# A change to a kernel

A Trainium2 kernel in raw Bass. Each change is traced through the code before it is run; then its result is given, and at the end why.

## The inputs

From the reference program:

~~~python
D_MODEL = 1024
BATCH = 1
SEQ = 1024
DEPTH = 1
DEC_BATCH = 8
DEC_SEQ = 4
PAST_LEN = 8192
PAGE_SIZE = 128
DN_HEADS = 8
DN_HEAD_DIM = 64
DN_WIDTH = DN_HEADS * DN_HEAD_DIM
QKV_DIM = 3 * DN_WIDTH
CONV_W = 4
DN_CHUNK = 64
S5_GROUP_CH = 16
S5_WIDTH = D_MODEL // 2
S5_GROUPS = S5_WIDTH // S5_GROUP_CH
S5_STATE = 64
IN_COLS = QKV_DIM + DN_WIDTH + 2 * DN_HEADS + S5_WIDTH + 2 * D_MODEL
MOE_GROUPS = 4
EXPERTS_PER_GROUP = 8
N_EXPERTS = MOE_GROUPS * EXPERTS_PER_GROUP
TOP_K = 2
EXPERT_FF = 256
RMS_EPS = 1e-6
L2_EPS = 1e-6
kernel_name = 'hybrid_gdn_s5_hmoe_step'
~~~

The reference program's inputs, by name, type and shape:

~~~text
x_prompt: float32 [1, 1024, 1024]
x_sample: float32 [8, 4, 1024]
state_conv: float32 [1, 8, 3, 1536]
state_delta: float32 [1, 8, 8, 64, 64]
state_ssm_re: float32 [1, 8, 32, 64]
state_ssm_im: float32 [1, 8, 32, 64]
norm_mix_w: float32 [1, 1024]
w_in: float32 [1, 1024, 4624]
conv_w: float32 [1, 4, 1536]
a_log: float32 [1, 8]
dt_bias: float32 [1, 8]
head_norm_w: float32 [1, 64]
w_a_up: float32 [1, 512, 1024]
s5_lambda_re: float32 [1, 32, 64]
s5_lambda_im: float32 [1, 32, 64]
s5_log_step: float32 [1, 32]
s5_b_re: float32 [1, 32, 64, 16]
s5_b_im: float32 [1, 32, 64, 16]
s5_c_re: float32 [1, 32, 16, 64]
s5_c_im: float32 [1, 32, 16, 64]
s5_d: float32 [1, 512]
w_glu: float32 [1, 512, 512]
w_b_up: float32 [1, 512, 1024]
w_o: float32 [1, 1024, 1024]
norm_ffn_w: float32 [1, 1024]
w_router_coarse: float32 [1, 1024, 4]
w_router_fine: float32 [1, 1024, 32]
w_expert_up: float32 [1, 32, 1024, 512]
w_expert_down: float32 [1, 32, 256, 1024]
norm_final_w: float32 [1024]
~~~

## The kernel

This version passes the check below. Parts that the changes do not touch are left out, as marked.

~~~python
from contextlib import ExitStack
import concourse.bass as bass
from concourse import mybir
F32 = mybir.dt.float32
I32 = mybir.dt.int32
ALU = mybir.AluOpType
ACT = mybir.ActivationFunctionType
AX = mybir.AxisListType.X
D = 1024
SEQ = 1024
NB, TS = 8, 4
NS = NB * TS
NT = SEQ + NS
KD = D // 128
TT_ = (NT + 127) // 128
# ... lines 16 to 28 left out
KS = K5 + NB
NG, EG = 4, 8
# ... lines 31 to 38 stand in the diff
KB0 = TBK // L
ARENA = 50020
# ... lines 41 to 50 left out
def hybrid_step(nc, x_p, x_s, st_conv, st_delta, st_re, st_im, norm_mix, w_in, conv_w, a_log, dt_bias, head_norm,
# ... lines 52 to 55 left out
    with ctx:
        def sb(name, shape, dt=F32):
            return ctx.enter_context(nc.sbuf_tensor(name, shape, dt))
        def dram(name, shape, dt=F32):
            return nc.dram_tensor(name, shape, dt, kind="Internal").ap()
# ... lines 61 to 65 left out
        z_d = dram("z_d", (HP, 128, NT))
        gate_d = dram("gate_d", (2, KD, 128, NT))
        kk_d = dram("kk_d", (HP, 2, NC_, C, C))
        t_d = dram("t_d", (HP, 2, NC_, C, C))
        na_d = dram("na_d", (HP, 2, NC_, HC, HC))
        gc_d = dram("gc_d", (H, SEQ))
        beta_d = dram("beta_d", (H, SEQ))
# ... lines 73 to 81 stand in the diff
        head_ones = sb("head_ones", [128, 128])
        head_sel = sb("head_sel", [H, HP, 128])
# ... lines 84 to 90 left out
        def at(off, *dims):
            n = 1
            for d in dims:
                n *= d
            v = arena[:, off:off + n]
            if len(dims) == 2:
                return v.rearrange("p (a b) -> p a b", a=dims[0])
            if len(dims) == 3:
                return v.rearrange("p (a b c) -> p a b c", a=dims[0], b=dims[1])
            return v
        hT = at(0, KD, NT)
        WR = KD * NT
        NWR = 3
# ... lines 104 to 202 left out
        x1 = at(q, TT_, D)
# ... lines 204 to 207 left out
        Y2 = at(q + 4096, 4, NT)
        SQ_AT = 7
        NWE = 3
        WU = [at(o, KD, 2 * FF) for o in (q - 4096, 0, 4096)]
        WD = [at(WR + i * 2048, 2, D) for i in range(NWE)]
        q2 = WR + NWE * 2048
# ... lines 214 to 224 stand in the diff
        h2T = [at(q + i * D, KD, 128) for i in range(2)]
        WRr = at(q + 2048, KD, 36)
        yg = [at(i * D, D) for i in range(2 * TT_)]
        xr = [at(q + 2336 + i * D, D) for i in range(2)]
        h2 = [at(q + 4384 + i * D, D) for i in range(2)]
        yout = [at(q + 4384 + i * D, D) for i in range(4)]
# ... lines 231 to 239 left out
        WB = at(q, D)
        q += D
        off = [q]
        def small(*dims):
            n = 1
            for d in dims:
                n *= d
            off[0] += n
            return at(off[0] - n, *dims)
        lg, lf = small(TT_, NG), small(TT_, NG, EG)
        m4, p4, ohg, sc4 = small(TT_), small(TT_), small(TT_, NG), small(TT_, NG)
        fs, fm, oh8, sc8 = small(TT_, EG), small(TT_, EG), [small(TT_, EG) for _ in range(2)], small(TT_, EG)
        m8, w12, e2 = [small(TT_) for _ in range(2)], [small(TT_) for _ in range(2)], small(TT_)
        E12 = [small(TT_, NG, EG) for _ in range(2)]
        Mt, Pfx, slot, sc32 = small(TT_, E), small(TT_, E), small(TT_, E), small(TT_, E)
# ... lines 255 to 267 stand in the diff
        N1 = sb("N1", [128, 4, HP, NC_])
# ... lines 269 to 273 left out
        st = sb("st", [128, 8])
        P = ctx.enter_context(nc.psum_tensor("P", [128, 8, 512], F32))
# ... lines 276 to 280 left out
        s_w = [sem(f"s_wr{i}") for i in range(NWR)]
        s_job = sem("s_job")
        s_jev = sem("s_jev")
        s_6 = sem("s_6")
# ... lines 285 to 362 left out
        s_wb = sem("s_wb")
# ... lines 364 to 366 left out
        s_h2 = sem("s_h2")
        s_h2d = [sem("s_h2d0"), sem("s_h2d1")]
# ... lines 369 to 375 left out
        s_zid = sem("s_zid")
        s_sct = sem("s_sct")
        s_idn = sem("s_idn")
        s_idx = sem("s_idx")
        s_te = sem("s_te")
        s_yz = sem("s_yz")
        s_wd = [sem(f"s_wd{i}") for i in range(NWE)]
        s_xg = [sem("s_xg0"), sem("s_xg1")]
        s_up = sem("s_up")
        s_ga = sem("s_ga")
        s_ha = sem("s_ha")
        s_dn = sem("s_dn")
        s_yoa = sem("s_yoa")
        s_yov = sem("s_yov")
        s_yod = [sem("s_yod0"), sem("s_yod1")]
# ... lines 391 to 401 left out
        s_hat = sem("s_hat")
        s_xgT6 = sem("s_xgT6")
        s_xgT7 = sem("s_xgT7")
# ... lines 405 to 420 left out
        JOBS = [("u", j) for j in range(4)] + [("z", j) for j in range(4)] + [("g", j) for j in range(8)]
        N_JOBS_S5 = len(JOBS)
        J_W, J_Y = 5, 12
        AB = len(JOBS)
# ... lines 425 to 458 left out
        def expert_tiles(eng, run):
            run(0, E)
            eng.wait_ge(s_te, 1)
            count = eng.value_load(te_i[0:1, NTILE:NTILE + 1], min_val=0, max_val=NTILE)
# ... lines 463 to 466 left out
        X_PARTS, Z_PARTS = 4, 8
# ... lines 468 to 471 left out
        def _(pool):
# ... lines 473 to 490 left out
            pool.sem_inc(s_yz, 1)
# ... lines 492 to 529 left out
            pool.wait_ge(s_yz, 1 + 16 * (X_PARTS + Z_PARTS))
            for p, i in enumerate(WORD):
                n = rows(i)
                pool.wait_ge(s_h2, p + 1)
                pool.wait_ge(s_pos, p + 1)
                if p == TT_ - 1:
# ... lines 536 to 546 stand in the diff
                pool.wait_ge(s_zid, 16)
                for b in range(2):
                    pool.wait_ge(s_h2s[b], H2S[b] + 16 * ((TT_ + 1 - b) // 2))
                for i in range(TT_):
                    n = rows(i)
                    for j in range(2):
                        pool.indirect_dma_start(idx_d, bass.IndirectOffsetOnAxis(ypos_i[0:n, j, i:i + 1], 0),
                                                tokf[0:n, i:i + 1], None).then_inc(s_sct, 16)
                pool.wait_ge(s_idx, 1)
            def run(lo, hi):
                if lo == E:
                    further_rows()
                for i in range(lo, hi):
                    if i >= 2:
# ... lines 561 to 572 stand in the diff
                if p >= GDEPTH and summed_by_pe(p - GDEPTH):
                    pool.wait_ge(s_job, N_JOBS + (p - GDEPTH) // 2 + 1)
                elif p >= GDEPTH:
                    pool.wait_ge(s_acc, (p - GDEPTH) // 2 + 1)
                for j in range(2):
                    pool.indirect_dma_start(yg[2 * i + j][0:n], None, y_d,
# ... lines 579 to 581 left out
        def _(pe):
            n6, n7 = [0], [0]
            def bank6():
                if n6[0]:
                    pe.wait_ge(s_6f, n6[0])
                n6[0] += 1
                return P[:, 6, :]
# ... lines 589 to 593 left out
            def job(n, between=None):
                pe.wait_ge(s_w[n % NWR], w_count(n))
# ... lines 596 to 612 left out
            pe.transpose(bank6()[:, 0:65], PARN[0:65, :], ident[0:65, 0:65]).then_inc(s_6, 1)
            def first_job(j, k0):
                if (j, k0) == (0, 0):
                    pe.wait_ge(s_w[0], w_count(0))
# ... lines 617 to 621 left out
            for i in range(TT_):
# ... lines 623 to 629 left out
                m.then_inc(s_6, 1)
# ... lines 631 to 639 left out
            def discretized():
# ... lines 641 to 645 left out
                m.then_inc(s_6, 1)
# ... lines 647 to 688 left out
            m.then_inc(s_6, 1)
# ... lines 690 to 748 left out
            def samples(m):
                pe.wait_ge(s_vs, m - AB)
                pe.transpose(bank7()[0:NS, 0:128], VS[:, "qkv".index(JOBS[m][0])].rearrange("p t n -> p (t n)"),
                             ident).then_inc(s_7, 1)
# ... lines 753 to 772 left out
            for n in range(AB, N_JOBS_QKV + 2):
                def between(k):
# ... lines 775 to 791 left out
                    if post1(m) and k == (6 if JOBS[m - 1][0] == "v" and JOBS[m][0] == "q" else
                                          5 if JOBS[m][0] == "k" or m == AB + 1 else 7):
                        pe.wait_ge(s_conv, m - AB)
                        pe.transpose(bank7()[0:3 + 3 * NB, 0:128], CV[:, m % 2, :], ident).then_inc(s_7, 1)
# ... lines 796 to 807 left out
            i.then_inc(s_6, 1)
            for n in range(N_JOBS_QKV + 2, N_JOBS):
                hp = n - N_JOBS_QKV - 2
                def decay_rows(k):
                    if hp < HP and k in (0, 2):
                        q = k // 2
                        pe.matmul(bank6()[:, :], head_sel[:, hp, :], gc_row[0:H, 512 * q:512 * q + 512], start=True,
                                  stop=True).then_inc(s_6, 1)
# ... lines 816 to 828 left out
            def first(q):
# ... lines 830 to 839 left out
            for q in range(2 * HP):
# ... lines 841 to 851 left out
                i.then_inc(s_6, 1)
# ... lines 853 to 871 left out
            for c in range(NC_):
# ... lines 873 to 897 left out
                i.then_inc(s_6, 1)
# ... lines 899 to 914 left out
            i.then_inc(s_6, 1)
# ... lines 916 to 936 left out
            def h2_transposed(i):
                n = rows(WORD[i])
                if i == 0:
                    pe.wait_ge(s_wb, 48)
                pe.wait_ge(s_h2, i + 1)
# ... lines 942 to 946 left out
            def router(i):
# ... lines 948 to 952 left out
                m.then_inc(s_6, 1)
            def places(i):
# ... lines 955 to 961 left out
                m.then_inc(s_6, 1)
            for b, o0, count in turned_groups:
# ... lines 964 to 971 left out
                m.then_inc(s_7 if b == 5 else s_6, 1)
# ... lines 973 to 1038 left out
            places(TT_ - 1)
            def gathered(i):
# ... lines 1041 to 1048 stand in the diff
                n = rows(WORD[last])
                pe.wait_ge(s_xg[0], 16)
                pe.wait_ge(s_x1, TT_ - 1)
# ... lines 1052 to 1066 stand in the diff
                pe.wait_ge(s_hat, i + 1)
                pe.wait_ge(s_wd[i % NWE], 16 * (i // NWE + 1))
                if i >= 2:
# ... lines 1070 to 1084 stand in the diff
                    gathered(lo)
                for i in range(lo, hi):
                    pe.wait_ge(s_w[i % NWE], up_count(i))
                    pe.wait_ge(s_xgT6, i + 1)
                    if i >= 2:
                        pe.wait_ge(s_ha, i - 1)
# ... lines 1091 to 1098 stand in the diff
                    if i > lo:
                        down(i - 1)
# ... lines 1101 to 1107 stand in the diff
                pe.wait_ge(s_yov, hi)
            expert_tiles(pe, run)
            pe.wait_ge(s_mix, 2)
            for p, i in enumerate(ORDER):
# ... lines 1112 to 1122 left out
        def _(dve):
            link = Count(dve, s_dve)
            n6 = [0]
            def bank6(b=6):
                n6[0] += 1
                dve.wait_ge(s_6, n6[0])
                return P[:, b, :]
            def read6(ins):
                ins.then_inc(s_6f, 1)
                dve.wait_ge(s_6f, n6[0])
# ... lines 1133 to 1136 left out
            def h_tile(i):
# ... lines 1138 to 1140 left out
                dve.wait_ge(s_6, 2 + i)
# ... lines 1142 to 1192 left out
            bk = bank6()
# ... lines 1194 to 1203 left out
            small = (sq[:, 2, :], sq[:, 3, :])
# ... lines 1205 to 1298 left out
            def y_evict(a):
                if a % 2 == 0:
                    bk = bank6()
                else:
                    dve.wait_ge(s_7, N7_X + a // 2 + 1)
                    bk = P[:, 7, :]
                for b in range(2):
                    g = 2 * a + b
                    ins = dve.scalar_tensor_tensor(Y5[:, g, :], U[:, g, :], Dt[:, g:g + 1], bk[:, b * KS:(b + 1) * KS],
# ... lines 1308 to 1370 left out
            for n in QSTEPS:
# ... lines 1372 to 1374 left out
                if post1(m):
# ... lines 1376 to 1380 left out
                    dve.wait_ge(s_raw, m - AB)
                    sa = acc[:, SEQ:NT].rearrange("p (n t) -> p n t", n=NB)
                    for i in range(1, 4):
# ... lines 1384 to 1386 left out
                        ins = dve.scalar_tensor_tensor(sa, sr[:, :, i:i + TS], wcol, sa, ALU.mult, ALU.add)
# ... lines 1388 to 1390 left out
                    dve.wait_ge(s_conv, m - AB)
                if n == AB + 6:
                    dve.wait_ge(s_gcd, 16 * (2 + 2 * TS + 2))
                    dve.tensor_tensor(NA, gcP[:, 0, :].unsqueeze(2).broadcast_to([128, C, C]),
                                      gcP[:, 0, :].unsqueeze(1).broadcast_to([128, C, C]), ALU.subtract).then_inc(s_pairm, 1)
# ... lines 1396 to 1421 left out
            bk = bank6().rearrange("p (q a b c) -> p q a b c", q=4, a=HP, b=2)
# ... lines 1423 to 1485 left out
            for c in range(NC_):
# ... lines 1487 to 1489 left out
                bk = bank6()
                dve.tensor_tensor(S2[(c + 1) % 2].rearrange("p a b -> p (a b)"), Sd.rearrange("p a b -> p (a b)"),
                                  bk[:, 0:HP * DH], ALU.add).then_inc(s_S, 1)
# ... lines 1493 to 1528 left out
            def router(p):
                i = WORD[p]
                n = rows(i)
                bk = bank6()
                link(dve.tensor_copy(lg[0:n, i, :], bk[0:n, 0:NG]))
                read6(dve.tensor_copy(lf[0:n, i].rearrange("p a b -> p (a b)"), bk[0:n, NG:NG + E]))
            dve.wait_ge(s_io, 1)
# ... lines 1536 to 1542 stand in the diff
                link(dve.scalar_tensor_tensor(scratch, v, top, desf[:, 0:n], ALU.is_equal, ALU.mult))
                link(dve.tensor_reduce(highest, scratch, AX, ALU.max))
                link(dve.tensor_scalar(o, scratch, highest, None, ALU.is_equal))
            def choose(p):
                i = WORD[p]
                c = slice(i, i + 1)
# ... lines 1549 to 1566 left out
                dve.tensor_tensor(upto, Pfx[:, p, :], Mt[:, i, :], ALU.add).then_inc(s_M, 1)
                dve.wait_ge(s_M, p + 1)
# ... lines 1569 to 1575 stand in the diff
                else:
                    link(ins)
                    read6(dve.tensor_copy(cnt, bk[:, E:2 * E]))
                link(dve.tensor_tensor(slot[:, i, :], slot[:, i, :], sc32[:, 0, :], ALU.add))
                if p == TT_ - 1:
                    dve.tensor_scalar(in_first, columns, slot[:, i, 0:1], Mt[:, i, 0:1], ALU.is_equal, ALU.mult).then_inc(s_in, 1)
# ... lines 1582 to 1595 left out
            def normalised(p):
# ... lines 1597 to 1600 left out
                link(dve.reciprocal(st[0:n, a + 3:a + 4], st[0:n, a + 2:a + 3]))
                if p == 0:
                    dve.wait_ge(s_wb, 48)
                if p >= 2:
# ... lines 1605 to 1612 stand in the diff
                bank6()
                read6(dve.tensor_copy(turned_group(o0, count), P[:, b, 0:PAIRED * count]))
# ... lines 1615 to 1647 left out
            dve.tensor_tensor(sc4, lg, bc(m4, NG), ALU.subtract).then_inc(s_ex, 1)
            dve.tensor_tensor(m8[1], m8[1], m8[0], ALU.subtract).then_inc(s_ex, 1)
            dve.wait_ge(s_ex, 2)
            def mixing_weights():
                dve.wait_ge(s_exa, 2)
                link(dve.tensor_reduce(p4, sc4, AX, ALU.add))
                link(dve.tensor_scalar(e2, m8[1], 1.0, None, ALU.add))
                link(dve.tensor_tensor(p4, p4, e2, ALU.mult))
# ... lines 1656 to 1668 stand in the diff
                                       tilef[0:1, t].unsqueeze(2).broadcast_to([1, nt, E]), ALU.is_le))
                link(dve.tensor_reduce(o_te[0:1, t], done, AX, ALU.add))
            def tile_table():
                link(dve.tensor_scalar(o_te[0:1], o_te[0:1], float(E - 1), None, ALU.min))
# ... lines 1673 to 1679 stand in the diff
                link(dve.tensor_reduce(e2, sc32, AX, ALU.add))
                link(dve.tensor_tensor(sc32, g(E12[j]), e_of(before), ALU.mult))
                link(dve.tensor_reduce(y_pos, sc32, AX, ALU.add))
                link(dve.tensor_tensor(y_pos, y_pos, e2, ALU.subtract))
                link(dve.tensor_scalar(y_pos, y_pos, SKIP, None, ALU.subtract))
                link(dve.scalar_tensor_tensor(y_pos, pos[:, j, :], SKIP, y_pos, ALU.is_ge, ALU.mult))
                link(dve.tensor_tensor(y_pos, y_pos, pos[:, j, :], ALU.add))
                link(dve.tensor_copy(ypos_i[:, j, :], y_pos))
            def gathered(i):
# ... lines 1689 to 1718 stand in the diff
                    if i == 4:
                        dve.sem_inc(s_te, 1)
                    if i == 6:
                        for p in range(1, TT_, 2):
                            for j in range(2):
                                m = dve.tensor_scalar(DG[:, 2 * (p // 2) + j, :], ident, w12[j][:, ORDER[p]:ORDER[p] + 1], None,
                                                      ALU.mult)
                        m.then_inc(s_mix, 1)
# ... lines 1727 to 1733 stand in the diff
            expert_tiles(dve, run)
            dve.wait_ge(s_wf, 16)
# ... lines 1736 to 1760 left out
        def _(act):
# ... lines 1762 to 1787 left out
            def evacuate(n, func):
# ... lines 1789 to 1791 left out
                act.activation(blocks3(o[:, 0:NT]), P[:, b:b + NBK, 0:TBK], func).then_inc(s_jev, 1)
# ... lines 1793 to 1801 left out
            for i in range(TT_):
# ... lines 1803 to 1807 left out
                act.activation(xsq[0:n, :], xt[i][0:n, :], ACT.Square, accum_out=st[0:n, a:a + 1]).then_inc(s_xsq, 1)
# ... lines 1809 to 1818 left out
            def u_job(n):
# ... lines 1820 to 1826 left out
                act.activation(o[:, L - TS:L, K5:KS], P[:, b + NBK - 1, TBK - NS:TBK].rearrange("p (n t) -> p t n", t=TS),
                               ACT.Copy).then_inc(s_jev, 1)
# ... lines 1829 to 1832 left out
            bk = bank7()
# ... lines 1834 to 1838 left out
            bk = bank7().rearrange("p (q a c) -> p q a c", q=4, a=8)
# ... lines 1840 to 1887 left out
            bk = bank7()
# ... lines 1889 to 1910 left out
            act.wait_ge(s_job, AB + 1)
# ... lines 1912 to 1917 left out
            act.wait_ge(s_jev, AB + 1)
# ... lines 1919 to 1928 left out
            rows_of = [stage[1][:, 128 * i:128 * i + 128] for i in range(8)]
# ... lines 1930 to 1957 left out
            for n in QSTEPS:
                m = n - 1
                if post1(m):
# ... lines 1961 to 1966 left out
                    last = TBK * (NBK - 1)
# ... lines 1968 to 1970 left out
                    act.activation(sr[:, :, 3:7], P[:, b + NBK - 1, SEQ - last:TBK].rearrange("p (n t) -> p n t", n=NB),
                                   ACT.Copy).then_inc(s_jev, 1)
# ... lines 1973 to 1977 left out
                    act.wait_ge(s_raw, m - AB)
                m = n - 2
                if post1(m):
                    kind, hp = JOBS[m]
                    if kind == "v":
                        src, func = ACC[m % 2], ACT.Silu
                        act.wait_ge(s_conv, m - AB)
# ... lines 1985 to 1990 left out
                    act.activation(VS[:, "qkv".index(kind)].rearrange("p t n -> p n t"),
                                   src[:, SEQ:NT].rearrange("p (n t) -> p n t", n=NB), func).then_inc(s_vs, 1)
                    act.wait_ge(s_vs, m - AB)
# ... lines 1994 to 2010 left out
                if post1(m):
                    bk = bank7()
# ... lines 2013 to 2016 left out
                if post1(m) and JOBS[m][0] != "v":
                    act.wait_ge(s_conv, m - AB)
# ... lines 2019 to 2032 left out
                if post1(m):
                    bk = bank7()
# ... lines 2035 to 2058 left out
            def w_chunk(c):
                act.activation(wT[c % 2].rearrange("p a b -> p (a b)"), bank7()[:, 0:HP * C], ACT.Copy, scale=-1.0).then_inc(s_wT, 1)
                act.wait_ge(s_wT, c + 1)
                act.sem_inc(s_7f, 1)
            def blocks(q):
                act.wait_ge(s_db, q + 1)
                act.activation(Td[q % 2].rearrange("p c i -> p (c i)"), P[:, 2 * (q % 2), :], ACT.Copy).then_inc(s_dr, 1)
# ... lines 2066 to 2078 left out
            for c in range(NC_):
# ... lines 2080 to 2082 left out
                act.activation(QT[:, :, 64 * c:64 * c + 64], P[:, 2 + c % 2, 0:256].rearrange("p (a b) -> p a b", a=HP),
                               ACT.Copy).then_inc(s_oc, 1)
# ... lines 2085 to 2109 left out
            def root_of_squares(p):
# ... lines 2111 to 2114 left out
                if p >= 2:
                    act.wait_ge(s_h2, p - 1)
                act.activation(junk[0:n, :], x1[0:n, i, :], ACT.Square, accum_out=st[0:n, a:a + 1]).then_inc(s_sq3, 1)
# ... lines 2118 to 2134 left out
            act.activation(m8[1], m8[1], ACT.Exp).then_inc(s_exa, 1)
            def gathered(i):
# ... lines 2137 to 2160 stand in the diff
                        down(i - 1)
                down(hi - 1)
            act.wait_ge(s_yz, 1 + 16 * (X_PARTS + Z_PARTS))
            expert_tiles(act, run)
            act.preload_act_table_set("sqrt_and_others")
            for p, i in enumerate(ORDER):
# ... lines 2167 to 2176 left out
                act.activation(JF[0:n, :], o, ACT.Square, accum_out=st[0:n, a:a + 1]).then_inc(s_sqf, 1)
# ... lines 2178 to 2181 left out
        def _(sp):
            def weights(n):
                if n >= NWR:
                    sp.wait_ge(s_job, n - NWR + 1)
                if JOBS[n][0] == "ab":
                    for i in range(2):
                        c = COL_AB + i * H
                        sp.dma_start(wring[n % NWR][:, :, 32 * i:32 * i + H], w_view[:, :, c:c + H]).then_inc(s_w[n % NWR], 16)
                    return
                c = job_col(*JOBS[n])
                sp.dma_start(wring[n % NWR], w_view[:, :, c:c + 128]).then_inc(s_w[n % NWR], 16)
# ... lines 2193 to 2217 left out
            for s in range(L):
# ... lines 2219 to 2230 stand in the diff
            for j in range(4):
                sp.wait_ge(s_y5, j + 1)
                g = slice(8 * j, 8 * j + 8)
# ... lines 2234 to 2241 left out
            for d, (os_, op) in enumerate(((re_s, re_p), (im_s, im_p))):
                sp.dma_start(os_[0].rearrange("n (a b) p -> (n a) (b p)", b=2), FINO[:, d, :]).then_inc(s_out, 16)
                sp.dma_start(op[0, 0].rearrange("(a b) p -> a (b p)", b=2), FINO[0:GA, 2 + d, :]).then_inc(s_out, 16)
            for n in range(N_JOBS_S5, N_JOBS_QKV):
                weights(n)
                if n == AB:
# ... lines 2248 to 2255 stand in the diff
                    sp.dma_start(gc_d, gc_row[0:H, :]).then_inc(s_gcd, 16)
                    sp.dma_start(beta_d, G0[32:32 + H, 0:SEQ]).then_inc(s_gcd, 16)
                    for q, rows_ in enumerate((G1[0:H], G0[32:32 + H])):
                        for t in range(TS):
                            sp.dma_start(gs_d[q, t].rearrange("n h -> h n"), rows_[:, SEQ + t:NT:TS],
# ... lines 2261 to 2338 left out
            for u in range(4, NBK * KD):
# ... lines 2340 to 2342 left out
                if u == 14:
# ... lines 2344 to 2352 stand in the diff
                    sp.wait_ge(s_x1, p - 1)
                src = x_p[0, 128 * i:128 * i + 128, :] if i < 8 else x_s.rearrange("b t d -> (b t) d")
# ... lines 2355 to 2362 stand in the diff
                if p >= 1:
                    t = WORD[p - 1]
                    sp.wait_ge(s_h2, p)
                    sp.dma_start(h2_d[128 * t:128 * t + rows(t), :], h2[(p - 1) % 2][0:rows(t), :]).then_inc(s_h2s[(p - 1) % 2], 16)
            sp.wait_ge(s_half, HALF)
            expert_up(1, 1)
            t = WORD[TT_ - 1]
# ... lines 2370 to 2376 stand in the diff
                e = i if i < E else sp.value_load(te_i[0:1, i:i + 1], min_val=0, max_val=E - 1)
                expert_up(e, b)
                sp.wait_ge(s_dn, i - NWE + 1)
                expert_down(e, b)
            for b in range(2):
                sp.wait_ge(s_xg[b], 16)
            sp.wait_ge(s_wt, TT_)
            expert_up(2, 2)
            sp.wait_ge(s_xgT6, 1)
            sp.wait_ge(s_xgT7, 1)
            expert_down(2, 2)
# ... lines 2388 to 2394 stand in the diff
                    sp.dma_start(WF, norm_final.rearrange("(a d) -> a d", a=1).broadcast_to([128, D])).then_inc(s_wf, 16)
            expert_tiles(sp, run)
            for p, i in enumerate(ORDER):
# ... lines 2398 to 2400 left out
            for b in range(4):
# ... lines 2402 to 2407 stand in the diff
        'w_router_coarse', 'w_router_fine', 'w_expert_up', 'w_expert_down', 'norm_final_w']
_OUTS = [(1, SEQ, D), (NB, TS, D), (1, 1, 3, QKV), (1, 1, H, DH, DH), (1, 1, G, P5), (1, 1, G, P5),
# ... lines 2410 to 2425 left out
~~~

## The check

Each version is built for the chip and then run in the instruction-level simulator with its race detector on. The run must end, and the outputs must be finite and agree with the reference within bounds. A version can fail by a data race, a semaphore race, a deadlock, NaN or inf, wrong values, a read of memory that it has not written, or a refusal by the build. The simulator fills memory that was never written with NaN and refuses most reads of bytes that still belong to an earlier tile.

## Change 1, to the kernel above

~~~diff
--- before.py
+++ after.py
@@ -31,8 +31,10 @@
 E = NG * EG
 FF = 256
 EPS = 1e-6
-NTILE = (2 * NT + E * 127) // 128
+RT, STRIP = 96, 32
+NSTRIP = RT // STRIP
 TGROUP = 4
+NTILE = E + TGROUP * -(-((2 * NT + E * (RT - 1)) // RT - E) // TGROUP)
 CONV_ROWS = 4 * 12
 NBK = 3
 TBK = NT // NBK
@@ -73,9 +75,9 @@
         gs_d = dram("gs_d", (2, TS, NB, H))
         qs_d = dram("qs_d", (3, TS, NB, DN))
         h2_d = dram("h2_d", (NT, D))
-        x_d = dram("x_d", (E * 128, D))
-        idx_d = dram("idx_d", (NTILE * 128, 1))
-        y_d = dram("y_d", (NTILE * 128, D))
+        x_d = dram("x_d", (E * RT, D))
+        idx_d = dram("idx_d", (NTILE * RT, 1))
+        y_d = dram("y_d", (NTILE * RT, D))
         os_d = dram("os_d", (TS, NB, DN))
         shift_id = sb("shift_id", [128, 128 + (L - 1) * GC])
         ident = shift_id[:, 0:128]
@@ -214,11 +216,11 @@
         xg = [at(q2 + i * D, D) for i in range(2)]
         xg_first = at(WR + NWE * 2048 - 2048, D)
         first_banks = (2, 3)
-        xgT = [at(q2 + 2048 + i * D, KD, 128) for i in range(2)]
-        yo = [at(q2 + 4096 + i * D, D) for i in range(2)]
+        xgT = [at(q2 + 2048 + i * D, KD, RT) for i in range(2)]
+        yo = [at(q2 + 4096 + i * D, D - FF) for i in range(2)]
         gact = [at(q2 + 6144 + i * FF, FF) for i in range(2)]
         hact = [at(q2 + 6656 + i * FF, FF) for i in range(2)]
-        hactT = [at(q2 + 7168 + i * 256, 2, 128) for i in range(2)]
+        hactT = [at(q2 + 7168 + i * 256, 2, RT) for i in range(2)]
         assert q2 + 7680 <= q - 4096
         JF = at(q - 4096, D)
         q += 9216
@@ -255,13 +257,14 @@
         tot, tiles, incl, before, cnt, e_slot = [small(E) for _ in range(6)]
         zero = sb("zero", [128, 128])
         te_i = sb("te_i", [1, NTILE + 1], I32)
-        NOV = NTILE - E
+        NOV, OWN = NTILE - E, 3
+        assert NOV % OWN == 0 and NOV // OWN <= TT_
         SKIP = 8192.0
         pos, y_pos = small(2, TT_), small(TT_)
         pos_i, ypos_i, idx_i, tok_i, des_i = [small(n).bitcast(I32) for n in (2 * TT_, 2 * TT_, NTILE, TT_, NTILE)]
         pos_i = pos_i.rearrange("p (a b) -> p a b", a=2)
         ypos_i = ypos_i.rearrange("p (a b) -> p a b", a=2)
-        tokf, desf, tilef, idx_n, o_te = small(TT_), small(EG), small(NTILE), small(128)[0:NTILE], small(NOV)
+        tokf, desf, tilef, idx_n, o_te = small(TT_), small(EG), small(NTILE), small(RT)[0:NTILE], small(NOV)
         assert off[0] <= ARENA, off[0]
         PX = sb("PX", [128, 4, 2, C])
         columns, in_first = [PX[:, i].rearrange("p a b -> p (a b)") for i in range(2)]
@@ -536,11 +539,11 @@
                     pool.wait_ge(s_xg[0], 16)
                 for j in range(2):
                     pool.indirect_dma_start(x_d, bass.IndirectOffsetOnAxis(pos_i[0:n, j, i:i + 1], 0), h2[p % 2][0:n, :],
-                                            None, bounds_check=E * 128 - 1, oob_is_err=False).then_inc(s_h2d[p % 2], 16)
+                                            None, bounds_check=E * RT - 1, oob_is_err=False).then_inc(s_h2d[p % 2], 16)
                 if p == TT_ - 2:
                     for b in range(2):
                         pool.wait_ge(s_h2d[b], 32 * ((TT_ - b) // 2))
-                    pool.dma_start(xg_first, x_d[0:128, :]).then_inc(s_xg[0], 16)
+                    pool.dma_start(xg_first[0:RT], x_d[0:RT, :]).then_inc(s_xg[0], 16)
             for b in range(2):
                 pool.wait_ge(s_h2d[b], 32 * ((TT_ + 1 - b) // 2))
             def further_rows():
@@ -561,12 +564,12 @@
                         pool.wait_ge(s_xgT7, i - 1)
                         pool.wait_ge(s_xgT6, i - 1)
                     if 0 < i < E:
-                        pool.dma_start(xg[i % 2], x_d[128 * i:128 * i + 128, :]).then_inc(s_xg[i % 2], 16)
+                        pool.dma_start(xg[i % 2][0:RT], x_d[RT * i:RT * i + RT, :]).then_inc(s_xg[i % 2], 16)
                     elif i >= E:
-                        pool.indirect_dma_start(xg[i % 2], None, h2_d, bass.IndirectOffsetOnAxis(idx_i[:, i:i + 1], 0)
+                        pool.indirect_dma_start(xg[i % 2][0:RT], None, h2_d, bass.IndirectOffsetOnAxis(idx_i[0:RT, i:i + 1], 0)
                                                 ).then_inc(s_xg[i % 2], 16)
                 for b in range(2):
-                    pool.wait_ge(s_yod[b], 16 * hi // 2)
+                    pool.wait_ge(s_yod[b], 32 * hi // 2)
             expert_tiles(pool, run)
             for p, i in enumerate(ORDER):
                 n = rows(i)
@@ -1041,8 +1044,8 @@
                 pe.wait_ge(s_xg[i % 2], 16 * (i // 2 + 1))
                 for bank, s_b, k0 in ((bank6(), s_6, 0), (bank7(), s_7, 4)):
                     for k in range(4):
-                        m = pe.transpose(bank[:, k * 128:k * 128 + 128], xg[i % 2][:, (k0 + k) * 128:(k0 + k + 1) * 128],
-                                         ident)
+                        m = pe.transpose(bank[:, k * RT:k * RT + RT], xg[i % 2][0:RT, (k0 + k) * 128:(k0 + k + 1) * 128],
+                                         ident[0:RT, 0:RT])
                     m.then_inc(s_b, 1)
             def first_gathered():
                 last = TT_ - 1
@@ -1052,15 +1055,15 @@
                 banks = [P[:, b, :] for b in first_banks]
                 for bank, k0 in zip(banks, (0, 4)):
                     for k in range(4):
-                        pe.matmul(bank[:, k * 128:k * 128 + 128], xg_first[:, (k0 + k) * 128:(k0 + k + 1) * 128], ident,
-                                  start=k == 0, stop=False)
+                        pe.matmul(bank[:, k * RT:k * RT + RT], xg_first[0:RT, (k0 + k) * 128:(k0 + k + 1) * 128],
+                                  ident[0:RT, 0:RT], start=k == 0, stop=False)
                 pe.wait_ge(s_in, IN_SET)
                 bank6()
                 bank7()
                 for bank, s_b, k0 in zip(banks, (s_6, s_7), (0, 4)):
                     for k in range(4):
-                        m = pe.matmul(bank[:, k * 128:k * 128 + 128],
-                                      h2[last % 2][0:n, (k0 + k) * 128:(k0 + k + 1) * 128], in_first[0:n, :],
+                        m = pe.matmul(bank[:, k * RT:k * RT + RT],
+                                      h2[last % 2][0:n, (k0 + k) * 128:(k0 + k + 1) * 128], in_first[0:n, 0:RT],
                                       start=False, stop=k == 3)
                     m.then_inc(s_b, 1)
             def down(i):
@@ -1070,15 +1073,22 @@
                     pe.wait_ge(s_yoa, i - 1)
                     pe.wait_ge(s_yov, i - 1)
                 b = 2 + 2 * (i % 2)
-                for o in range(2):
+                rows_of = [hactT[i % 2][:, :, STRIP * s:STRIP * s + STRIP] for s in range(NSTRIP)]
+                for o, n, last in ((0, 512, (0, 1)), (1, FF, (2,))):
                     for k in range(2):
-                        m = pe.matmul(P[:, b + o, :], hactT[i % 2][:, k, :], WD[i % NWE][:, k, 512 * o:512 * o + 512],
-                                      start=k == 0, stop=k == 1)
+                        for s in range(NSTRIP):
+                            m = pe.matmul(P[STRIP * s:STRIP * s + STRIP, b + o, 0:n], rows_of[s][:, k, :],
+                                          WD[i % NWE][:, k, 512 * o:512 * o + n], start=k == 0, stop=k == 1,
+                                          skip_group_check=True)
+                        for j, s in enumerate(last):
+                            m = pe.matmul(P[RT:128, b + o, FF * j:FF * j + FF], rows_of[s][:, k, :],
+                                          WD[i % NWE][:, k, D - FF:D], start=k == 0 and j == 0, stop=k == 1,
+                                          skip_group_check=True)
                 m.then_inc(s_dn, 1)
             def run(lo, hi):
                 if lo == E:
                     pe.wait_ge(s_idn, 16)
-                    pe.transpose(bank6()[:, 0:NTILE], idx_n[:], ident[0:NTILE, 0:NTILE]).then_inc(s_6, 1)
+                    pe.transpose(bank6()[0:RT, 0:NTILE], idx_n[:], ident[0:NTILE, 0:NTILE]).then_inc(s_6, 1)
                 if lo == 0:
                     first_gathered()
                 else:
@@ -1091,8 +1101,13 @@
                     for k in range(KD):
                         if k == 4:
                             pe.wait_ge(s_xgT7, i + 1)
-                        m = pe.matmul(P[:, i % 2, :], xgT[i % 2][:, k, :], WU[i % NWE][:, k, :], start=k == 0,
-                                      stop=k == KD - 1)
+                        rows_of = [xgT[i % 2][:, k, STRIP * s:STRIP * s + STRIP] for s in range(NSTRIP)]
+                        for s in range(NSTRIP):
+                            m = pe.matmul(P[STRIP * s:STRIP * s + STRIP, i % 2, 0:384], rows_of[s], WU[i % NWE][:, k, 128:512],
+                                          start=k == 0, stop=k == KD - 1, skip_group_check=True)
+                        for s in range(NSTRIP):
+                            m = pe.matmul(P[RT:128, i % 2, 128 * s:128 * s + 128], rows_of[s], WU[i % NWE][:, k, 0:128],
+                                          start=k == 0 and s == 0, stop=k == KD - 1, skip_group_check=True)
                     m.then_inc(s_up, 1)
                     if i + 1 < hi:
                         gathered(i + 1)
@@ -1101,7 +1116,8 @@
                     pe.wait_ge(s_ha, i + 1)
                     bank = bank6()
                     for k in range(2):
-                        m = pe.transpose(bank[:, 128 * k:128 * k + 128], hact[i % 2][:, 128 * k:128 * k + 128], ident)
+                        m = pe.transpose(bank[:, RT * k:RT * k + RT], hact[i % 2][0:RT, 128 * k:128 * k + 128],
+                                         ident[0:RT, 0:RT])
                     m.then_inc(s_6, 1)
                 down(hi - 1)
                 pe.wait_ge(s_yoa, hi)
@@ -1536,7 +1552,7 @@
             link(dve.tensor_copy(tokf, tok_i[:]))
             link(dve.tensor_copy(tilef, des_i[:]))
             link(dve.tensor_scalar(desf, tilef[:, 0:EG], -1.0, float(EG), ALU.mult, ALU.add))
-            link(dve.tensor_scalar(e_slot, tilef[:, 0:E], 128.0, None, ALU.mult))
+            link(dve.tensor_scalar(e_slot, tilef[:, 0:E], float(RT), None, ALU.mult))
             link(dve.memset(Pfx[:, 0, :], 0.0))
             link(dve.tensor_tensor_scan(columns, ones[:], ones[:], -1.0, ALU.mult, ALU.add))
             def first_largest(o, v, top, scratch, highest, n):
@@ -1569,7 +1585,7 @@
             def places(p):
                 i = WORD[p]
                 bk = bank6()
-                link(dve.tensor_scalar(sc32[:, 0, :], bk[:, 0:E], 128.0, SKIP, ALU.is_ge, ALU.mult))
+                link(dve.tensor_scalar(sc32[:, 0, :], bk[:, 0:E], float(RT), SKIP, ALU.is_ge, ALU.mult))
                 ins = dve.tensor_tensor(slot[:, i, :], bk[:, 0:E], e_slot, ALU.add)
                 if p < TT_ - 1:
                     read6(ins)
@@ -1605,8 +1621,9 @@
                     dve.wait_ge(s_h2d[p % 2], 32 * (p // 2))
                     dve.wait_ge(s_h2s[p % 2], H2S[p % 2] + 16 * (p // 2))
                     dve.wait_ge(s_7, N7_R(p - 2))
-                dve.scalar_tensor_tensor(h2[p % 2][0:n, :], x1[0:n, i, :], st[0:n, a + 3:a + 4], WB[0:n, :], ALU.mult,
-                                         ALU.mult).then_inc(s_h2, 1)
+                turn = lambda v: v.rearrange("n (p k) -> n p k", k=KD)
+                dve.scalar_tensor_tensor(h2[p % 2][0:n, :].rearrange("n (k p) -> n p k", k=KD), turn(x1[0:n, i, :]),
+                                         st[0:n, a + 3:a + 4], turn(WB[0:n, :]), ALU.mult, ALU.mult).then_inc(s_h2, 1)
             for b, o0, count in turned_groups:
                 if b == 5:
                     continue
@@ -1656,13 +1673,13 @@
                 link(dve.reciprocal(w12[0], p4))
                 link(dve.tensor_tensor(w12[1], w12[0], m8[1], ALU.mult))
             def further_tiles():
-                link(dve.tensor_scalar(tiles, cnt, 1 / 128, 63.5 / 128, ALU.mult, ALU.add))
+                link(dve.tensor_scalar(tiles, cnt, 1 / RT, (RT / 2 - 0.5) / RT, ALU.mult, ALU.add))
                 link(dve.tensor_scalar(tiles, tiles, MAGIC, MAGIC, ALU.add, ALU.subtract))
                 link(dve.tensor_scalar(tiles, tiles, 1.0, 0.0, ALU.subtract, ALU.max))
                 link(dve.tensor_tensor_scan(incl, ones[:, 0:E], tiles, 0.0, ALU.mult, ALU.add))
                 link(dve.tensor_tensor(before, incl, tiles, ALU.subtract))
             def owners(h):
-                nt = NOV // 2
+                nt = NOV // OWN
                 t = slice(nt * h, nt * h + nt)
                 done = sc32[0:1, 0:nt, :]
                 link(dve.tensor_tensor(done, incl[0:1].unsqueeze(1).broadcast_to([1, nt, E]),
@@ -1673,7 +1690,7 @@
                 link(dve.tensor_copy(te_i[:, E:NTILE], o_te[0:1]))
                 link(dve.tensor_scalar(incl, incl, float(E), None, ALU.add))
                 link(dve.tensor_copy(te_i[:, NTILE:NTILE + 1], incl[0:1, E - 1:E]))
-                link(dve.tensor_scalar(before, before, 128.0, 128.0 * (E - 1), ALU.mult, ALU.add))
+                link(dve.tensor_scalar(before, before, float(RT), float(RT * (E - 1)), ALU.mult, ALU.add))
             def result_rows(j):
                 e_of = lambda v: v.unsqueeze(1).broadcast_to([128, TT_, E])
                 link(dve.tensor_tensor(sc32, g(E12[j]), e_of(e_slot), ALU.mult))
@@ -1689,30 +1706,31 @@
                 bk = bank6() if i > 0 else bank6(first_banks[0])
                 if i >= 2:
                     dve.wait_ge(s_up, i - 1)
-                dve.tensor_copy(xgT[i % 2][:, 0:4].rearrange("p a b -> p (a b)"), bk).then_inc(s_xgT6, 1)
+                dve.tensor_copy(xgT[i % 2][:, 0:4].rearrange("p a b -> p (a b)"), bk[:, 0:4 * RT]).then_inc(s_xgT6, 1)
                 dve.wait_ge(s_xgT6, i + 1)
                 dve.sem_inc(s_6f, 1)
             def down(i):
                 dve.wait_ge(s_dn, i + 1)
                 if i >= 2:
-                    dve.wait_ge(s_yod[i % 2], 16 * (i // 2))
-                dve.tensor_copy(yo[i % 2][:, 512:1024], P[:, 3 + 2 * (i % 2), :]).then_inc(s_yov, 1)
+                    dve.wait_ge(s_yod[i % 2], 32 * (i // 2))
+                dve.tensor_copy(yo[i % 2][:, 512:512 + FF], P[:, 3 + 2 * (i % 2), 0:FF]).then_inc(s_yov, 1)
             def run(lo, hi):
                 if lo == E:
-                    read6(dve.tensor_copy(idx_i[:], bank6()[:, 0:NTILE]))
+                    read6(dve.tensor_copy(idx_i[0:RT], bank6()[0:RT, 0:NTILE]))
                     dve.sem_inc(s_idx, 1)
                 gathered(lo)
                 for i in range(lo, hi):
                     if i + 1 < hi:
                         gathered(i + 1)
                     dve.wait_ge(s_ga, i + 1)
-                    dve.tensor_tensor(hact[i % 2], gact[i % 2], P[:, i % 2, FF:2 * FF], ALU.mult).then_inc(s_ha, 1)
+                    dve.tensor_tensor(hact[i % 2][0:RT].rearrange("n (k p) -> n p k", k=2), gact[i % 2][0:RT].rearrange("n (p k) -> n p k", k=2),
+                                      P[0:RT, i % 2, 128:384].rearrange("n (p k) -> n p k", k=2), ALU.mult).then_inc(s_ha, 1)
                     if i == 1:
                         mixing_weights()
                         further_tiles()
                     if i == 2:
-                        owners(0)
-                        owners(1)
+                        for h in range(OWN):
+                            owners(h)
                         tile_table()
                     if i in (3, 4):
                         result_rows(i - 3)
@@ -1727,7 +1745,7 @@
                     if i > lo:
                         down(i - 1)
                     bk = bank6()
-                    dve.tensor_copy(hactT[i % 2].rearrange("p a b -> p (a b)"), bk[:, 0:2 * 128]).then_inc(s_hat, 1)
+                    dve.tensor_copy(hactT[i % 2].rearrange("p a b -> p (a b)"), bk[:, 0:2 * RT]).then_inc(s_hat, 1)
                     dve.wait_ge(s_hat, i + 1)
                     dve.sem_inc(s_6f, 1)
                 down(hi - 1)
@@ -2137,24 +2155,30 @@
                 bk = bank7() if i > 0 else bank7(first_banks[1])
                 if i >= 2:
                     act.wait_ge(s_up, i - 1)
-                act.activation(xgT[i % 2][:, 4:8].rearrange("p a b -> p (a b)"), bk, ACT.Copy).then_inc(s_xgT7, 1)
+                act.activation(xgT[i % 2][:, 4:8].rearrange("p a b -> p (a b)"), bk[:, 0:4 * RT], ACT.Copy).then_inc(s_xgT7, 1)
                 act.wait_ge(s_xgT7, i + 1)
                 act.sem_inc(s_7f, 1)
             def down(i):
                 act.wait_ge(s_dn, i + 1)
                 if i >= 2:
-                    act.wait_ge(s_yod[i % 2], 16 * (i // 2))
+                    act.wait_ge(s_yod[i % 2], 32 * (i // 2))
                 act.activation(yo[i % 2][:, 0:512], P[:, 2 + 2 * (i % 2), :], ACT.Copy).then_inc(s_yoa, 1)
                 act.wait_ge(s_yoa, i + 1)
                 act.wait_ge(s_yov, i + 1)
-                act.dma_start(y_d[128 * i:128 * i + 128, :], yo[i % 2]).then_inc(s_yod[i % 2], 16)
+                yt = y_d[RT * i:RT * i + RT, :]
+                act.dma_start(yt[:, 0:D - FF], yo[i % 2][0:RT]).then_inc(s_yod[i % 2], 16)
+                act.dma_start(yt[:, D - FF:D].rearrange("(s p) d -> p s d", s=NSTRIP),
+                              yo[i % 2][RT:128].rearrange("p (s d) -> p s d", s=NSTRIP)).then_inc(s_yod[i % 2], 16)
             def run(lo, hi):
                 gathered(lo)
                 for i in range(lo, hi):
                     act.wait_ge(s_up, i + 1)
                     if i >= 2:
                         act.wait_ge(s_ha, i - 1)
-                    act.activation(gact[i % 2], P[:, i % 2, 0:FF], ACT.Silu).then_inc(s_ga, 1)
+                    for s in range(NSTRIP):
+                        h = slice(STRIP * s, STRIP * s + STRIP)
+                        act.activation(gact[i % 2][h, 0:128], P[RT:128, i % 2, 128 * s:128 * s + 128], ACT.Silu)
+                    act.activation(gact[i % 2][0:RT, 128:FF], P[0:RT, i % 2, 0:128], ACT.Silu).then_inc(s_ga, 1)
                     if i + 1 < hi:
                         gathered(i + 1)
                     if i > lo:
@@ -2219,12 +2243,12 @@
                 sp.dma_start(U[s * GC:(s + 1) * GC], u_d.rearrange("g c s k -> s c g k")[s]).then_inc(s_U, 16)
             def cleared(rows_, count):
                 sp.wait_ge(s_yz, 1)
-                sp.dma_start(rows_.rearrange("(p t) d -> p (t d)", p=128).rearrange("p (a b) -> p a b", b=128),
-                             zero[:].unsqueeze(1).broadcast_to([128, count * D // 128 // 128, 128])).then_inc(s_yz, 16)
+                sp.dma_start(rows_.rearrange("(p t) d -> p (t d)", p=RT).rearrange("p (a b) -> p a b", b=128),
+                             zero[0:RT].unsqueeze(1).broadcast_to([RT, count * D // RT // 128, 128])).then_inc(s_yz, 16)
             for n in range(8, J_Y + 3):
                 weights(n)
                 if 9 <= n < 9 + X_PARTS:
-                    part = E * 128 // X_PARTS
+                    part = E * RT // X_PARTS
                     cleared(x_d[part * (n - 9):part * (n - 8)], part)
             sp.wait_ge(s_HB, 3)
             sp.dma_start(wglu, w_glu[0].rearrange("(k p) n -> p k n", p=128)).then_inc(s_ygT, 16)
@@ -2248,8 +2272,8 @@
                     sp.dma_start(abp[:, 0:1], a_log.rearrange("a h -> h a")).then_inc(s_abp, 16)
                     sp.dma_start(abp[:, 1:2], dt_bias.rearrange("a h -> h a")).then_inc(s_abp, 16)
                 if AB < n <= AB + Z_PARTS:
-                    part = (NTILE - E) * 128 // Z_PARTS
-                    first = 128 * E + part * (n - AB - 1)
+                    part = (NTILE - E) * RT // Z_PARTS
+                    first = RT * E + part * (n - AB - 1)
                     cleared(y_d[first:first + part], part)
                 if n == AB + 3:
                     sp.wait_ge(s_ab, 4)
@@ -2344,9 +2368,9 @@
                     sp.wait_ge(s_o2, HP * NBK)
                     sp.dma_start(W_O, w_o[0].rearrange("(k p) n -> p k n", p=128)).then_inc(s_wo, 16)
             def expert_up(e, b):
-                sp.dma_start(WU[b], w_eu[0, e].rearrange("(k p) f -> p k f", p=128)).then_inc(s_w[b], 16)
+                sp.dma_start(WU[b], w_eu[0, e].rearrange("(p k) f -> p k f", p=128)).then_inc(s_w[b], 16)
             def expert_down(e, b):
-                sp.dma_start(WD[b], w_ed[0, e].rearrange("(k p) f -> p k f", p=128)).then_inc(s_wd[b], 16)
+                sp.dma_start(WD[b], w_ed[0, e].rearrange("(p k) f -> p k f", p=128)).then_inc(s_wd[b], 16)
             sp.wait_ge(s_mix, 1)
             for p, i in enumerate(WORD):
                 if p >= 2:
@@ -2355,8 +2379,8 @@
                 sp.dma_start(xr[p % 2][0:rows(i), :], src).then_inc(s_xr[p % 2], 16)
                 if p == 1:
                     sp.dma_start(WB, norm_ffn.broadcast_to([128, D])).then_inc(s_wb, 16)
-                    sp.dma_start(WRr[:, :, 0:NG], w_rc[0].rearrange("(k p) n -> p k n", p=128)).then_inc(s_wb, 16)
-                    sp.dma_start(WRr[:, :, NG:NG + E], w_rf[0].rearrange("(k p) n -> p k n", p=128)).then_inc(s_wb, 16)
+                    sp.dma_start(WRr[:, :, 0:NG], w_rc[0].rearrange("(p k) n -> p k n", p=128)).then_inc(s_wb, 16)
+                    sp.dma_start(WRr[:, :, NG:NG + E], w_rf[0].rearrange("(p k) n -> p k n", p=128)).then_inc(s_wb, 16)
                     expert_up(0, 0)
                     expert_down(0, 0)
                     expert_down(1, 1)
@@ -2370,7 +2394,7 @@
             sp.wait_ge(s_h2, TT_)
             sp.dma_start(h2_d[128 * t:128 * t + 128, :], h2[(TT_ - 1) % 2]).then_inc(s_h2s[(TT_ - 1) % 2], 16)
             sp.wait_ge(s_io, 1)
-            sp.dma_start(idx_d.rearrange("(t p) a -> t (p a)", p=128), idx_n[:]).then_inc(s_zid, 16)
+            sp.dma_start(idx_d.rearrange("(t p) a -> t (p a)", p=RT), idx_n[:]).then_inc(s_zid, 16)
             def expert(i):
                 b = i % NWE
                 sp.wait_ge(s_up, i - NWE + 1)
@@ -2388,7 +2412,7 @@
             def run(lo, hi):
                 if lo == E:
                     sp.wait_ge(s_sct, 16 * 2 * TT_)
-                    sp.dma_start(idx_n[:], idx_d.rearrange("(t p) a -> t (p a)", p=128)).then_inc(s_idn, 16)
+                    sp.dma_start(idx_n[:], idx_d.rearrange("(t p) a -> t (p a)", p=RT)).then_inc(s_idn, 16)
                 for i in range(max(lo, EARLY), hi):
                     expert(i)
                 if hi == E:
@@ -2402,6 +2426,7 @@
                 sp.wait_ge(s_out4[b], STORED[b] + 16 * ((TT_ + 3 - b) // 4))
             for sm in s_cvo:
                 sp.wait_ge(sm, sent[sm])
+            sp.wait_ge(s_zid, 16)
 _INS = ['x_prompt', 'x_sample', 'state_conv', 'state_delta', 'state_ssm_re', 'state_ssm_im', 'norm_mix_w', 'w_in',
         'conv_w', 'a_log', 'dt_bias', 'head_norm_w', 'w_a_up', 's5_lambda_re', 's5_lambda_im', 's5_log_step',
         's5_b_re', 's5_b_im', 's5_c_re', 's5_c_im', 's5_d', 'w_glu', 'w_b_up', 'w_o', 'norm_ffn_w',
~~~

### Trace

1. Hunks in order.
- Constants: `RT`=96, `STRIP`=32, `NSTRIP`=3, new `NTILE`.
- `x_d`, `idx_d`, `y_d` get `RT` rows per tile.
- `xgT`, `hactT` narrow to `RT`; `yo` to 768 columns.
- `OWN`=3, an assert, `idx_n` is `small(RT)`.
- Pool: scatter bound, gathers into `[0:RT]`, `s_yod` wait `32 * hi // 2`.
- PE `gathered`, `first_gathered`: `RT` columns per block in banks 6/7 and 2/3.
- PE `down`: strip matmuls into banks b, b+1, with partitions 96:128 in use.
- PE `run`: index transpose, up strips in banks 0/1, `hact` transposes.
- DVE: `e_slot`, `places`, permuted `h2` write, `further_tiles`, `owners`, `tile_table`, narrower copies, `s_yod` 32, permuted `hact`.
- ACT: `gathered`, `down` with two DMAs on `s_yod`, four Silu instructions into `gact`.
- SP: `cleared`, "(p k)" weight layouts, `idx_d`, final `s_zid` wait.

2. Sizes. NT=1056, TT_=9, E=32. (2112+32·95)//96 = 5152//96 = 53; 53−32 = 21 rounds up to 24. `NTILE`=56, `NOV`=24, 24//3 = 8 ≤ 9, so the assert holds and `sc32[0:1, 0:8]` fits. The most overflow tiles arise with one expert holding 1056 rows twice over: 2·(11−1) = 20 ≤ 24. The small area grows by three `NTILE` arrays (48→56, +24) and `o_te` (+8), and `idx_n` shrinks by 32: net 0, so the `ARENA` assert is as before. The loop over groups in `expert_tiles` is left out.

3. Clearing. `x_d`: part = 3072/4 = 768 rows, 8 per partition, b-count 768·1024/96/128 = 64 = 8192/128. `y_d`: part = 24·96/8 = 288, 3 per partition, 288·1024/96/128 = 24 = 3072/128. The DMA count is unchanged, so `1 + 16 * (X_PARTS + Z_PARTS)` stands.

4. Permutation of D. `h2` viewed "n (k p) -> n p k" takes `x1` viewed "n (p k) -> n p k": column k·128+p holds x1[p·8+k]. After the transpose of block k, partition p holds feature p·8+k. "(p k) f -> p k f" puts row p·8+k of `w_eu` at WU[p,k], and the router weights likewise. `h2_d`, `x_d` and `first_gathered` all copy from `h2`. Does anything else read `h2` in natural order? No printed line does; the residual uses `x1`.

5. Up matmuls. Partitions 32s:32s+32, columns 0:384, hold W columns 128:512. Partitions 96:128, columns 128s:128s+128, hold W columns 0:128 for strip s. The Trainium skill, "PSUM — Partial Sum Buffer", says the first-matmul flag clears the bits of the bank only on the quadrants written, and a later matmul overwrites where the bit is clear. Each strip starts its own quadrant at k=0. In quadrant 3 only s=0 starts; s=1,2 find clear bits on disjoint columns and overwrite at k=0, then add for k=1..7. All operands are K=128, one row tile, different column tiles.

6. Gate and value. The value is W 256:512, that is PSUM columns 128:384, which DVE reads. Gate 0:128 comes from quadrant 3 into `gact[h, 0:128]`; gate 128:256 is PSUM 0:128 into `gact[0:RT, 128:FF]`. The partition shift is between 32-aligned starts. `hact` column k·128+p holds feature 2p+k, matching WD[p,k] = row 2p+k. The mapping is consistent.

7. The four Silu instructions: only the last carries `.then_inc(s_ga, 1)`. They write disjoint regions of `gact`, so no same-engine hazard lies among them. The same skill page states that the ScalarE queue is strict FIFO, which is issue order; completion of the first three by the time of the fourth's increment is not stated there. DVE `wait_ge(s_ga, i + 1)` is therefore the only guard, and this stays a possible race, not a certain one. ACT and DVE do not overlap on bank i%2 beyond that, and the rewrite at i+2 waits on `s_ha >= i + 1`.

8. Down matmuls. Bank b: strips hold outputs 0:512; quadrant 3 holds outputs 768:1024 for s=0 (columns 0:256, start) and s=1 (256:512, overwrite on clear bits). Bank b+1: strips hold 512:768 in 0:256; quadrant 3 holds s=2, j=0, start. ACT copies all 128×512 of bank b and DVE 128×256 of bank b+1; every element was written. `yo[96:128]` is then s0, s1, s2 at 256 each, and "(s p) d -> p s d" sends it to row 32s+p, columns 768:1024. The two DMA destinations are disjoint.

9. `s_yod[b]` now receives two DMAs per tile, in flight together. Tile 0: two increments of 16, total 32. `down(2)` on ACT and DVE waits 32·1 = 32, the full total of both. Can tile 2's DMAs fill it early? They are issued after ACT's own wait for 32. Tile 30: wait 32·15 = 480, the sum of tiles 0..28. Pool at hi=32: 32·32//2 = 512 = 16 tiles × 32 per parity. No wait lands on a value between the pair, so the semaphore is unambiguous.

10. `first_gathered`. Four matmuls over K=96 write columns 0:384 on all 128 partitions, start at k=0 only. The second pass adds `h2` through `in_first[:, 0:96]`. An overflowing slot carries +8192 and matches no column below 96. Readers take `0:4 * RT`, all written. `xgT[:, 0:4]` is 384 contiguous values; `hactT` is 192, from `bank[:, 0:192]`.

11. Tile counts. (cnt+47.5)/96 rounds: cnt=0 gives 0.495→0, 1→0.505→1, 96→1.495→1, 97→1.505→2. The margin 0.005 far exceeds the fp32 error of 1/96. For an overflow row, pos = rank+96e+8192 > 3071, so the scatter skips it. y_pos = pos + (96·before+96·31 − 96e − 8192) = rank−96 + 96·32 + 96·before, at most below 56·96. That is the right row.

12. Indices. `idx_n` is 56×96; its transpose lands in `[0:96, 0:56]`, is copied to `idx_i[0:RT]`, and only `idx_i[0:RT]` is read. Who first writes `idx_n`, and the iota behind `tilef` and `des_i`, is left out; both follow the tile shapes. The new `sp.wait_ge(s_zid, 16)` is met by the unconditional DMA that increments 16.

13. Rows 96:128 of `xg`, `xg_first`, `gact`, `hact` are no longer written, and each printed reader is cut to `0:RT`. The final `yg` gather reads only rows given by `ypos_i`, written whole in step 8.

14. Weighing. No fault is certain on the printed lines. The riskiest new accesses are the shared quadrant-3 groups, closed by `start=k == 0 and s == 0` and `start=k == 0 and j == 0`, and the Silu writes of step 7, guarded by `s_ga` on the last of them. A refusal of the output at partition 96 or the partition-shifted activation remains conceivable but no printed rule forbids it. The forecast is a pass.

Verdict before the run: it passes the check (chance of passing: 66 in 100).

### Result

The version passed the check. It also gave the right result on a Trainium2 chip.

## Why change 1 passed

A near version failed with a semaphore race:

~~~text
SemaphoreRace: The program ends on core 0 but no engine of the core is ordered after these semaphore increments. Wait for each on core 0 before the program ends (a plain Pool drain also waits for Pool's own DMAs):
  semaphore $211 s_zid: SP (I-16188) (incremented it to 16)
~~~

From that version to this one:

~~~diff
--- before.py
+++ after.py
@@ -2427,4 +2427,5 @@
             for sm in s_cvo:
                 sp.wait_ge(sm, sent[sm])
+            sp.wait_ge(s_zid, 16)
 _INS = ['x_prompt', 'x_sample', 'state_conv', 'state_delta', 'state_ssm_re', 'state_ssm_im', 'norm_mix_w', 'w_in',
         'conv_w', 'a_log', 'dt_bias', 'head_norm_w', 'w_a_up', 's5_lambda_re', 's5_lambda_im', 's5_log_step',
~~~

The weak place is the store `sp.dma_start(idx_d.rearrange(...), idx_n[:]).then_inc(s_zid, 16)`. SP issues it unconditionally. The only other printed wait on that semaphore is Pool's `pool.wait_ge(s_zid, 16)` inside `further_rows()`, which `run` calls only `if lo == E`, after `count` is loaded from `te_i`. The lines that branch on `count` are left out. Likely no expert overflowed 96 rows on these inputs, or that path is conditional, so the wait does not cover the end of the program.

The deciding rule comes from the message: the semaphore increment of every DMA must be ordered before some engine of the core when the program ends. The near version lacked the last line, and the run named exactly `s_zid`, incremented to 16 by SP (I-16188). The added `sp.wait_ge(s_zid, 16)` orders SP after that DMA on every path.

The kernel before the change has this DMA over [48, 128] instead of [56, 96], and passed without this wait.

The other risks held: the quadrant-3 groups start once, by `start=k == 0 and s == 0` and `start=k == 0 and j == 0`. The waits on `s_yod` are whole multiples of 32, one pair of DMAs each.

The trace in hindsight. Steps 5, 8 and 9 carried the pass. Step 12 only showed that the `s_zid` wait can be met; it missed that this wait closes a semaphore race, and step 14 did not rank it.

Step 2 is false at "2·(11−1) = 20" as "the most overflow tiles": counts 1056, 961 and 95 sum to 2112 and give 10+10+0 = 20, but 21 experts of 97 rows (2037) give 21. The bound 24 still holds.

Settled by the run: the build accepts outputs at partition 96 and the shifted Silu, and no race was reported on `s_ga`. Steps 2 and 12 rested on left-out lines (`expert_tiles`, first write of `idx_n`).

To carry over. When a DMA is issued unconditionally and its only waiter sits in a block that runs on a data-dependent count, check that some engine also waits for its semaphore before the program ends, especially after a change of tile size or tile count.
